# A change to a kernel

A Trainium2 kernel in raw Bass. Each change is traced through the code before it is run; then its result is given, and at the end why.

## The inputs

From the reference program:

~~~python
D_MODEL = 1024
BATCH = 1
SEQ = 512
DEPTH = 2
CHUNK = 64
Q_BLOCK = 128
A_HEADS = 8
A_HEAD_DIM = 64
A_WIDTH = A_HEADS * A_HEAD_DIM
IDX_HEADS = 8
IDX_DIM = 64
TOPK_MAX = 256
B_HEADS = 8
B_Q_LORA = 384
B_KV_LORA = 256
B_NOPE = 64
B_ROPE = 32
B_QK = B_NOPE + B_ROPE
B_V = 64
B_WIDTH = B_HEADS * B_V
ROPE_BASE = 10000.0
REL_BUCKETS = 32
REL_MAX_DIST = 128
D_FF = 2816
CONV_W = 3
EPS = 1e-6
IN_SIZES = (A_WIDTH, A_WIDTH, A_WIDTH,
            IDX_HEADS * IDX_DIM, IDX_DIM, IDX_HEADS,
            B_Q_LORA, B_KV_LORA, B_ROPE,
            D_MODEL, D_MODEL)
IN_COLS = 3 * A_WIDTH + IDX_HEADS * IDX_DIM + IDX_DIM + IDX_HEADS + B_Q_LORA + B_KV_LORA + B_ROPE + 2 * D_MODEL
DEPTH_2 = 1
HEAD_DIM = 64
DIL_PATTERNS = ((128, 1), (512, 4), (2048, 16))
DIL_BLOCK = 128
B_KV_HEADS = 2
B_GROUP = B_HEADS // B_KV_HEADS
CMP_LEN = 32
CMP_STRIDE = 16
CMP_HIDDEN = 128
SEL_BLOCK = 64
SEL_TOPN = 16
SEL_Q_CHUNK = 64
CMP_OVERLAP = (1.0, 2.0, 2.0, 2.0, 1.0)
WIN_LEN = 512
def setup_inputs(seed=0):
    out = dict(first_inputs(seed))
    for name, value in second_inputs(seed + 1).items():
        if name != "x":
            out[name + "_2"] = value
    return out
def setup_inputs(seed=0):
    import zlib
    import numpy as np
    out = dict(_drawn_inputs(seed))
    spreads = {}
    factors = {'rel_bias': 4.186,
     'norm_mix': 2.941,
     'a_q_norm': 8.0,
     'a_k_norm': 8.0,
     'b_cq_norm': 8.0,
     'b_ckv_norm': 8.0,
     'b_q_norm': 8.0,
     'b_k_norm': 8.0,
     'b_gate': 8.0,
     'conv_b': 4.359,
     'norm1_g_2': 8.0,
     'rel_bias_2': 5.532,
     'cmp_k_b1_2': 23.528,
     'cmp_v_b1_2': 64.0,
     'norm2_g_2': 4.819,
     'norm_f_g_2': 7.439}
    for name, (base, spread) in spreads.items():
        noise = np.random.default_rng([zlib.crc32(name.encode()), seed]).standard_normal(out[name].shape)
        drawn = base * np.exp(spread * noise) if base else spread * noise
        out[name] = jnp.asarray(drawn.astype(out[name].dtype))
    for name, factor in factors.items():
        out[name] = (out[name] * factor).astype(out[name].dtype)
    return out
~~~

## The kernel

This version passes the check below. Parts that the changes do not touch are left out, as marked.

~~~python
from contextlib import ExitStack
import numpy as np
import concourse.bass as bass
from concourse import mybir
F32 = mybir.dt.float32
F32R = mybir.dt.float32r
ALU = mybir.AluOpType
ACT = mybir.ActivationFunctionType
P = 128
S = 512
D = 1024
DC = D // P
LAYERS = 2
HEADS = 8
HD = 64
# ... lines 16 to 18 left out
QK, ROPE = 96, 32
FF = 2816
FC = FF // P
QB = S // P
NCMP = S // 16 - 1
EPS = 1e-6
GELU_C = (2 / np.pi) ** 0.5
NSMALL = 3
XPARTS = 4
BIG = 1e30
TAKEN, CLOSED = -3e38, -2e38
WT = 8
# ... lines 31 to 33 left out
ARENA = 54
WIN = 2 * P * 2 + P
PC_MIX = 0
# ... lines 37 to 66 left out
C_N = C_EPS + 1
W1_BLOCKS = dict(qi=32, misc=8, ki=8, cq=24, ckv=16, qa=32, ka=32, va=32, uqr=6, uqn=12, kn=8, fill=6, vb=8, merge=192,
                 out=64, up=352, down=176, pad=16)
W1_TILES = sum(W1_BLOCKS.values()) // WT
# ... lines 71 to 93 left out
    for n, key in enumerate(BESIDE_INDEX):
# ... lines 95 to 105 left out
    for part, (first, n) in enumerate(HALVES):
# ... lines 107 to 118 left out
    for part, (first, n) in enumerate(HALVES):
# ... lines 120 to 134 left out
NORMS_START = [("mix", DC)]
NORMS_1 = [("ffn", DC), ("next", DC)]
NORMS_2 = [("n2", DC), ("nf", DC)]
class Section:
# ... lines 139 to 142 left out
        count = {"v": 0, "a": 0}
        for n, (key, eng) in enumerate(tiles):
# ... lines 145 to 148 left out
        self.count = count
        self.norm_index = {k: n for n, (k, _) in enumerate(norms)}
        self.norms = len(norms)
        self.turns = len(items)
        self.pairs = len(items) // 2
        self.groups = len([0 for n in range(self.pairs) if closes(items[2 * n])])
        self.tile_done = sem(name + "tile_done")
        self.taken = {"v": sem(name + "tile_taken_v"), "a": sem(name + "tile_taken_a")}
        self.square_ready = sem(name + "square_ready")
        self.square_added = sem(name + "square_added")
        self.square_used = sem(name + "square_used")
        self.root_ready = sem(name + "root_ready")
        self.corrected = sem(name + "corrected")
# ... lines 162 to 171 left out
    def wait_done(self, eng, L, key):
        eng.wait_ge(self.tile_done, L * self.tiles + self.index[key] + 1)
    def wait_taken(self, eng, L, key):
        who, c = self.release[self.index[key]]
        eng.wait_ge(self.taken[who], L * self.count[who] + c)
# ... lines 177 to 183 stand in the diff
    with ExitStack() as ctx:
        def sb(name, shape, dt=F32):
            return ctx.enter_context(nc.sbuf_tensor(name, shape, dt))
        def sem(name):
            return ctx.enter_context(nc.semaphore(name))
# ... lines 189 to 193 left out
        cst = sb("cst", [P, C_N])
        p1 = sb("p1", [P, P1_N])
        p2 = sb("p2", [P, P2_N])
        pos = sb("pos", [P, 2, 16, 2], F32R)
        sq = sb("sq", [P, 3, S])
        rstd = sb("rstd", [P, S])
        rows_lo = sb("rows_lo", [P, S], F32R)
        spread_r = sb("spread_r", [P, 4 * P], F32R)
        newton = sb("newton", [P, S])
        work = sb("work", [P, 6, S])
        small = sb("small", [P, 128])
        tab = sb("tab", [32, 3 * HEADS])
        ident_r = sb("ident_r", [P, P], F32R)
        with nc.sbuf_tensor("arena", [P, ARENA, S], F32) as arena:
            pass
        arena_r = sb("arena_r", [P, ARENA, S], F32R)
        psum = [ctx.enter_context(nc.psum_tensor(f"out_tile{i}", [P, S], F32)) for i in range(4)]
        turn = [ctx.enter_context(nc.psum_tensor(f"turned{i}", [P, S], F32)) for i in range(2)]
        stat = [ctx.enter_context(nc.psum_tensor(f"stat{i}", [P, S], F32)) for i in range(2)]
        def chunks(first, n):
            return arena[:, first:first + n, :]
        def parts(hi, lo, step=1):
            def at(k, cols=slice(0, S), rows=slice(0, P)):
                return arena_r[rows, hi(k) if callable(hi) else hi + k * step, cols], \
                    arena_r[rows, lo(k) if callable(lo) else lo + k * step, cols]
            return at
        qa, ka, va, vb = chunks(0, 4), chunks(4, 4), chunks(8, 4), chunks(12, 4)
        h_mix = parts(16, 24)
        qn, qr, kn, kr = chunks(16, 4), chunks(20, 2), chunks(22, 4), chunks(26, 2)
        turned1 = chunks(28, 2 * SLOTS)
        qi, ki = chunks(32, 4), chunks(36, 1)
        misc, kr_all = chunks(37, 1), chunks(38, 1)
        rows_hi = arena_r[:, 39, :]
        cq, ckv = parts(40, 43), parts(46, 48)
# ... lines 228 to 231 left out
        mix_rstd = chunks(53, 1)
        y_a = parts(4, 0)
        y_b = parts(22, 16)
        h_ffn = parts(32, 40)
        merged = parts(lambda k: 8 + k, lambda k: 20 + k if k < 2 else 24 + k)
        hid = (0, 12)
        aq, ak, av, bq = chunks(0, 4), chunks(4, 4), chunks(8, 4), chunks(12, 4)
        kc, vc = parts(32, 34), parts(36, 38)
        gelu = parts(40, 42)
        k_cmp, v_cmp = chunks(44, 1), chunks(45, 1)
        gates = arena[:, 46, 0:QB * 24].rearrange("p (b n) -> p b n", n=24)
        ksl, kw, v2 = chunks(47, 2), chunks(49, 2), chunks(51, 2)
        turned2 = chunks(16, 2 * SLOTS)
# ... lines 245 to 252 stand in the diff
        cos, sin = cols(cst, C_COS, S), cols(cst, C_SIN, S)
        eps = cols(cst, C_EPS)
# ... lines 255 to 257 left out
        START = Section(sem, "start_", 1, [], NORMS_START, [])
        A = Section(sem, "one_", LAYERS, plan_first(), NORMS_1, ITEMS_1)
        B = Section(sem, "two_", 1, plan_second(), NORMS_2, ITEMS_2)
        landed = [sem(f"weights_landed{i}") for i in range(RING)]
        weights_begun = sem("weights_begun")
        load_x = [sem(f"load_x{i}") for i in range(XPARTS)]
        load_cst = sem("load_cst")
        load_p1 = sem("load_p1")
        load_p2 = sem("load_p2")
        load_small = sem("load_small")
        rows_done = sem("rows_done")
        rows_ready = sem("rows_ready")
        rows_kept = sem("rows_kept")
# ... lines 271 to 287 left out
        normed_hi = sem("normed_hi")
        h_ready = sem("h_ready")
# ... lines 290 to 293 left out
        hid_done = sem("hid_done")
# ... lines 295 to 306 left out
        def plain(eng):
            eng.sem_inc(waited, 1)
        @block.sync
        def _(sp):
            total = LAYERS * W1_TILES + W2_TILES
# ... lines 312 to 317 stand in the diff
                for s in range(RING):
                    sp.wait_ge(weights_split, i * RING + (s - RING + 1))
                    sp.dma_start(ring[:, s, :], stream[i * RING + s]).then_inc(landed[s], 16)
            for s in range(RING):
                sp.wait_ge(landed[s], 16 * (total // RING))
            for c in range(DC):
                sp.wait_ge(out_ready, c + 1)
                sp.dma_start(out_t[:, c, :], arena[:, c, :]).then_inc(out_done, 16)
            sp.wait_ge(out_done, 16 * DC)
        @block.tensor
        def _(pe):
            state = {"block": 0, "begin": False}
            def matmul(out, lhs, rhs, start, stop, **kw):
                for n, (l, r) in enumerate(((lhs[1], rhs[0]), (lhs[0], rhs[1]), (lhs[0], rhs[0]))):
                    ins = pe.matmul(out, l, r, start=start and n == 0, stop=stop and n == 2, **kw)
                    if state["begin"]:
                        ins.then_inc(weights_begun, 1)
                        state["begin"] = False
                return ins
            def stage(sec, L, tiles, base):
                def weight(i=None, per=0, wide=1):
                    b = state["block"]
                    state["block"] += wide
                    n, at = b // WT, slice(b % WT * P, (b % WT + wide) * P)
                    if b % WT == 0:
                        value = L * tiles + (base + n + 1)
                        if i is not None:
                            value = value + i * per
                        pe.wait_ge(weights_split, value)
                        state["begin"] = True
                    return w_hi[:, n % SPLIT, at], w_lo[:, n % SPLIT, at]
                def bank(key):
                    n = sec.tile_no(key)
                    if n >= 4:
                        eng, c = sec.release[n - 4]
                        pe.wait_ge(sec.taken[eng], L * sec.count[eng] + c)
                    return psum[n % 4]
                def linear(key, rhs, nk, m=P, ready=None, signal=h_ready):
                    ps = bank(key)
                    for k in range(nk):
                        w = weight()
                        if ready is not None:
# ... lines 360 to 365 stand in the diff
                            beside[k]()
                        w = weight(wide=4)
                        for b in range(QB):
                            ps = bank((name, b)) if k == 0 else psum[sec.tile_no((name, b)) % 4]
                            ins = matmul(ps[:, 0:width], lhs(k, slice(b * P, (b + 1) * P)), [part[:, 0:width] for part in w], start=(k == 0),
                                         stop=(k == nk - 1))
                            if k == nk - 1:
# ... lines 373 to 381 stand in the diff
                    for k in range(n):
# ... lines 383 to 412 left out
                def row_sums():
                    return latent_sums, head_sums, rope_sums, spread_rows
                def attention(score, values, turned, keys):
                    items, group = sec.items, 0
                    for i in range(sec.pairs + LAG_PV):
# ... lines 418 to 431 left out
                        if i >= LAG_PV:
# ... lines 433 to 439 left out
                            for k in range(nk):
                                for e in range(2):
                                    ins = pe.matmul(stat[group % 2][e * HD:(e + 1) * HD, b * P:(b + 1) * P],
                                                    values(pair[e], k),
                                                    turned[0:width, 2 * (m % SLOTS) + e, k * P:(k + 1) * P],
                                                    start=(opens(pair[0]) and k == 0),
                                                    stop=(closes(pair[0]) and k == nk - 1), skip_group_check=True)
# ... lines 447 to 474 stand in the diff
                A.wait_taken(pe, L, ("misc",))
                plain(pe)
                for b in range(QB):
                    ins = pe.transpose(ps[:, b * 32:(b + 1) * 32], misc[0:32, 0, b * P:(b + 1) * P], ident[0:32, 0:32])
                ins.then_inc(A.tile_done, 1)
                A.wait_taken(pe, L, ("ki",))
# ... lines 481 to 535 left out
                def score1(banks, pair):
# ... lines 537 to 560 left out
                    for e in range(2):
                        pe.matmul(banks[e][:, keys], ident_r[:, :], sel_r[:, b - 1, keys], start=False, stop=True)\
                          .then_inc(A.tile_done, 1)
# ... lines 564 to 567 left out
                pe.wait_ge(A.pv_taken, L * A.groups + A.groups)
                plain(pe)
# ... lines 570 to 597 stand in the diff
                    state["begin"] = False
                    pe.nop().then_inc(weights_begun, 1)
                pe.wait_ge(A.taken["a"], L * A.count["a"] + A.count["a"])
                pe.wait_ge(A.taken["v"], L * A.count["v"] + A.count["v"])
# ... lines 602 to 612 stand in the diff
                ps = bank(key)
                B.wait_taken(pe, 0, last)
                for k in range(16):
                    w = weight()
                    at = 2 * k % 16 * 32 + 2 * k // 16
# ... lines 618 to 672 left out
            pe.wait_ge(B.pv_taken, B.groups)
            plain(pe)
            linear_and_norm(lambda j: ("out", j), y_2, DC, "n2")
            for part, (first, n) in enumerate(HALVES):
                n0 = B.tile_no(("gate", first))
# ... lines 678 to 711 stand in the diff
                row = P * (WIN - 1)
                src = bass.AP(tensor=scratch.tensor, offset=t * HEADS * row + P - 1,
                              ap=[[WIN - 2, P], [row, HEADS], [1, S]])
                act.dma_start(dst[:, :, :], src).then_inc(signal, 16)
# ... lines 716 to 730 left out
            def row_root_of(L, norm, rows=P):
                n = ROW_NORMS.index(norm)
                act.wait_ge(row_used, L * len(SQUARES) + SQUARE_AT[dict(lat=("ckv", 1), qk=("ka", 3), b=("kn", 3))[norm]] + 1)
# ... lines 734 to 738 left out
                act.activation(newton[0:rows, :], rstd[0:rows, :], ACT.Square).then_inc(row_root, 1)
# ... lines 740 to 746 stand in the diff
                items = sec.items
                for n in range(len(items) + 2 * LAG_TURN):
# ... lines 749 to 754 left out
                    if n >= 2 * LAG_TURN:
# ... lines 756 to 760 left out
                        rows, w = (NCMP, P) if kind == "cmp" else (P, (b + 1) * P)
                        act.activation(turned[0:rows, m % (2 * SLOTS), 0:w], turn[m % 2][0:rows, 0:w], ACT.Copy)\
                           .then_inc(sec.turn_taken, 1)
            for k in range(DC):
# ... lines 765 to 775 stand in the diff
                    A.wait_done(act, L, key)
                    take(A, L, key, dst, rows)
# ... lines 778 to 782 left out
                    take_tile(("qi", c), qi[:, c, :])
                take_tile(("misc",), misc[0:96, 0, :], 96)
                take_tile(("ki",), ki[:, 0, :])
# ... lines 786 to 833 left out
                    n0 = A.tile_no(("up", 2 * first))
# ... lines 835 to 888 left out
        def _(dve):
            def took(ins, sec):
                ins.then_inc(sec.taken["v"], 1)
            def tile(sec, L, key):
                sec.wait_done(dve, L, key)
                return psum[sec.tile_no(key) % 4]
            def split(src, dst):
# ... lines 896 to 915 stand in the diff
                plain(dve)
                dve.scalar_tensor_tensor(out=t, in0=stat[ROW_STAT[norm]][0:rows, :], scalar=EPS, in1=t,
# ... lines 918 to 933 left out
                   .then_inc(spread_taken, 1)
# ... lines 935 to 941 stand in the diff
            def residual(sec, L, key, name=None):
                for j in range(DC):
# ... lines 944 to 962 stand in the diff
                    if i < sec.pairs:
                        for n in (2 * i, 2 * i + 1):
                            ps = tile(sec, L, ("score",) + items[n])
# ... lines 966 to 971 left out
                    if 1 <= i <= sec.pairs:
# ... lines 973 to 987 left out
                        dve.tensor_scalar(part, part, column, scale, ALU.mult,
                                          ALU.bypass if scale is None else ALU.mult).then_inc(sec.prob_odd, 1)
                    if i >= LAG_PV and closes(items[2 * (i - LAG_PV)]):
                        m = i - LAG_PV
                        kind, h, _ = items[2 * m]
                        dve.wait_ge(sec.pv_done, L * sec.pairs + m + 1)
                        split(stat[group % 2][:, :], target(kind, h // 2)).then_inc(sec.pv_taken, 1)
# ... lines 995 to 1009 stand in the diff
                    dve.tensor_scalar(p1[:, c:c + 1], p1[:, c:c + 1], factor, None, ALU.mult)
            dve.drain()
            dve.wait_ge(load_cst, 16)
# ... lines 1013 to 1024 stand in the diff
            dve.drain()
# ... lines 1026 to 1028 left out
            with dve.Fori(0, LAYERS) as L:
# ... lines 1030 to 1113 left out
                    kind, h, b = item
                    return maskb[:, (QB - 1 - b) * P:S] if kind == "b" else strips[:, h, (QB - 1 - b) * P:S]
# ... lines 1116 to 1122 stand in the diff
                                           ALU.mult), A)
                    A.wait_taken(dve, L, ("gb", j))
                    took(dve.tensor_tensor(work[:, 5, :], tile(A, L, ("pb", j))[:, :], work[:, 2 * (j % 2) + 1, :],
                                           ALU.mult), A)
# ... lines 1127 to 1134 left out
                for part, (first, n) in enumerate(HALVES):
                    n0 = A.tile_no(("up", 2 * first))
                    with dve.Fori(0, n // 2) as i:
# ... lines 1138 to 1155 left out
                                gated(0)
                        dve.drain()
# ... lines 1158 to 1166 stand in the diff
            for name, buf in (("kc", kc), ("vc", vc)):
                for g in range(2):
                    ps = tile(B, 0, (name, g))
                    places = []
                    for part in buf(g):
                        part = part.rearrange("p (r n) -> p r n", n=32)
# ... lines 1173 to 1208 left out
                took(dve.tensor_scalar(aq[:, c, :], tile(B, 0, ("aq", c))[:, :], -HD ** -0.5, None, ALU.mult), B)
            for c in range(4):
                took(dve.tensor_copy(ak[:, c, :], tile(B, 0, ("ak", c))[:, :]), B)
            for b in range(QB):
                took(dve.tensor_copy(av[:, b, :], tile(B, 0, ("av", b))[:, :]), B)
            for c in range(4):
                took(dve.tensor_scalar(bq[:, c, :], tile(B, 0, ("bq", c))[:, :], -HD ** -0.5, None, ALU.mult), B)
# ... lines 1216 to 1233 left out
            for part, (first, n) in enumerate(HALVES):
                n0 = B.tile_no(("gate", first))
                a0 = B.release[n0][1] - 1
                with dve.Fori(0, n // 2) as i:
                    for s in (1, 3):
                        dve.wait_ge(B.tile_done, i * 4 + (n0 + s + 1))
                        dve.wait_ge(B.taken["a"], i * 2 + (a0 + s // 2 + 1))
                        t = work[:, s - 1:s, :]
                        took(dve.tensor_tensor(t, psum[(n0 + s) % 4][:, :].unsqueeze(1), t, ALU.mult), B)
                        dve.drain()
# ... lines 1244 to 1253 stand in the diff
            def split_tile(number, s, arrived, reused):
# ... lines 1255 to 1327 left out
    nf = np.maximum(n, 1).astype(np.float32)
# ... lines 1329 to 1335 left out
def _constants():
# ... lines 1337 to 1359 left out
    dist = S - 1 - np.arange(WIN)
# ... lines 1361 to 1370 stand in the diff
    for g in range(0, P, 32):
# ... lines 1372 to 1378 left out
def _blocks(w, order="col", width=P):
    k = w.shape[0] // P
    n = -(-w.shape[1] // width)
    out = np.zeros((n, k, P, P), w.dtype)
    for j in range(n):
        part = w[:, j * width:(j + 1) * width]
        out[j, :, :, :part.shape[1]] = part.reshape(k, P, part.shape[1])
# ... lines 1386 to 1399 stand in the diff
def _columns(v):
    return v.reshape(-1, P).T
def _stream(a):
    parts = []
    for l in range(LAYERS):
        z = a["w_in"][l]
        sizes = (512, 512, 512, 512, 64, 8, QL, KVL, ROPE, D, D)
# ... lines 1407 to 1422 stand in the diff
    aq, ak, av, bq, kc, vc, ksl, vsl, kw, vw, gl = np.split(z, np.cumsum(sizes)[:-1], axis=1)
# ... lines 1424 to 1433 stand in the diff
    assert b.shape[0] == WT * (LAYERS * W1_TILES + W2_TILES)
# ... lines 1435 to 1444 left out
        for gain, plain, turned in ((a["b_q_norm"][l], PC_BQ, PC_BQR), (a["b_k_norm"][l], PC_BK, PC_BKR)):
# ... lines 1446 to 1456 left out
def kernel(**inputs):
# ... lines 1458 to 1460 left out
    par1, par2 = _parameters(a)
    consts, rows32, rows8 = _constants()
# ... lines 1463 to 1474 left out
    nc = bacc.Bacc("TRN2", target_bir_lowering=False, num_devices=1)
# ... lines 1476 to 1482 stand in the diff
    return np.ascontiguousarray(got.transpose(2, 1, 0)).reshape(1, S, D)
~~~

## The check

Each version is built for the chip and then run in the instruction-level simulator with its race detector on. The run must end, and the outputs must be finite and agree with the reference within bounds. A version can fail by a data race, a semaphore race, a deadlock, NaN or inf, wrong values, a read of memory that it has not written, or a refusal by the build. The simulator fills memory that was never written with NaN and refuses most reads of bytes that still belong to an earlier tile.

## Change 1, to the kernel above

~~~diff
--- before.py
+++ after.py
@@ -177,7 +177,9 @@
     def wait_summed(self, eng, L, name):
         eng.wait_ge(self.square_used, L * self.norms + self.norm_index[name] + 1)
     def wait_added(self, eng, L, name, k):
-        eng.wait_ge(self.square_added, L * self.norms * (DC - 1) + (self.norm_index[name] * (DC - 1) + k))
+        eng.wait_ge(self.square_added, L * self.norms * (DC - 2) + (self.norm_index[name] * (DC - 2) + k))
+    def wait_square(self, eng, L, name, k):
+        eng.wait_ge(self.square_ready, L * self.norms * DC + (self.norm_index[name] * DC + k + 1))
 def cols(ap, first, n=1):
     return ap[:, first:first + n]
 def two_blocks_kernel(nc, x_t, stream, par1, par2, consts, rows32, rows8, tables, spread, out_t, rows, scratch):
@@ -245,8 +247,10 @@
         strips_b = chunks(32, 8)
         y_2 = parts(4, lambda k: k if k < 4 else 8 + k)
         onehot = arena[0:32, 44:47, :].rearrange("p a b -> p (a b)")
-        rowmask = arena[0:HEADS, 47:51, :].rearrange("p a b -> p (a b)")
-        biasrow = arena[0:HEADS, 0:4, :].rearrange("p a b -> p (a b)")
+        rowmask = arena[0:2 * HEADS, 47:50, :].rearrange("p a b -> p (a b)")
+        biasrow = arena[0:2 * HEADS, 0:3, :].rearrange("p a b -> p (a b)")
+        bias_parts = ((stat[1], 0, HEADS, 0, 0, S), (psum[2], 0, 2 * HEADS, HEADS, WIN, S),
+                      (psum[3], 0, HEADS, 0, S, WIN - S), (psum[3], WIN - S, 2 * HEADS, HEADS, WIN + S, WIN - S))
         ident = cols(cst, C_ID, P)
         ones = cols(cst, C_ONE, P)
         perm = cols(cst, C_PERM, P)
@@ -312,6 +316,7 @@
             for i in range(XPARTS):
                 part = slice(i * DC // XPARTS, (i + 1) * DC // XPARTS)
                 sp.dma_start(x[:, part, :], x_t[:, part, :]).then_inc(load_x[i], 16)
+            sp.dma_start(cst[:, :], consts).then_inc(load_cst, 16)
             for s in range(RING):
                 sp.dma_start(ring[:, s, :], stream[s]).then_inc(landed[s], 16)
             with sp.Fori(1, total // RING) as i:
@@ -360,6 +365,16 @@
                             pe.wait_ge(signal, ready + (k + 1))
                         ins = matmul(ps[0:m, :], (w[0][:, 0:m], w[1][:, 0:m]), rhs(k), start=(k == 0), stop=(k == nk - 1))
                     ins.then_inc(sec.tile_done, 1)
+                def linear_pair(keys, rhs, nk, ready=None, signal=h_ready):
+                    banks = [bank(key) for key in keys]
+                    for k in range(nk):
+                        for ps in banks:
+                            w = weight()
+                            if ready is not None and ps is banks[0]:
+                                pe.wait_ge(signal, ready + (k + 1))
+                            ins = matmul(ps[:, :], w, rhs(k), start=(k == 0), stop=(k == nk - 1))
+                            if k == nk - 1:
+                                ins.then_inc(sec.tile_done, 1)
                 def token_major(name, lhs, nk, width=S, beside=None):
                     for k in range(nk):
                         if beside is not None and k in beside:
@@ -373,9 +388,13 @@
                                 ins.then_inc(sec.tile_done, 1)
                 def norm_sum(name):
                     m = sec.norm_index[name]
-                    sec.wait_added(pe, L, name, DC - 1)
+                    sec.wait_added(pe, L, name, DC - 2)
                     plain(pe)
-                    pe.matmul(stat[m % 2][:, :], ones, newton[:, :], start=True, stop=True).then_inc(sec.square_used, 1)
+                    pe.matmul(stat[m % 2][:, :], ones, newton[:, :], start=True, stop=False)
+                    sec.wait_square(pe, L, name, DC - 1)
+                    plain(pe)
+                    pe.matmul(stat[m % 2][:, :], ones, sq[:, (DC - 1) % 3, :], start=False, stop=True)\
+                      .then_inc(sec.square_used, 1)
                 def row_wait(key):
                     pe.wait_ge(row_square, L * len(SQUARES) + SQUARE_AT[key] + 1)
                 def latent_sums(name, n, g):
@@ -447,28 +466,27 @@
                             ins.then_inc(sec.pv_done, 1)
                             group += closes(pair[0])
                 def linear_and_norm(key, rhs, nk, name, ready=None, signal=None):
-                    for j in range(DC):
-                        linear(key(j), rhs, nk, ready=ready if j == 0 else None, signal=signal)
-                    norm_sum(name)
-                return weight, bank, linear, token_major, norm_sum, attention, linear_and_norm, row_sums()
-            pe.wait_ge(load_small, 16 * NSMALL)
-            for t in range(3):
-                for c, width in enumerate((S, WIN - S)):
-                    n = 2 * t + c
-                    if n >= 4:
-                        pe.wait_ge(rows_ready, n - 3)
-                    at = (t > 0) * WIN + c * S
-                    pe.matmul(psum[n % 4][0:HEADS, 0:width], tab[:, t * HEADS:(t + 1) * HEADS],
-                              onehot[:, at:at + width], start=True, stop=True).then_inc(rows_done, 1)
-            pe.wait_ge(rows_ready, 6)
+                    linear_pair((key(0), key(1)), rhs, nk, ready=ready, signal=signal)
+                    for j in range(2, DC):
+                        linear(key(j), rhs, nk)
+                    if name is not None:
+                        norm_sum(name)
+                return weight, bank, (linear, linear_pair), token_major, norm_sum, attention, linear_and_norm, row_sums()
             pe.wait_ge(load_cst, 16)
             stage(START, 0, 0, 0)[4]("mix")
+            pe.wait_ge(load_small, 16 * NSMALL)
+            for bank, to, rows_n, table, at, width in bias_parts:
+                pe.matmul(bank[0:rows_n, to:to + width], tab[:, table:table + rows_n], onehot[:, at:at + width],
+                          start=True, stop=True).then_inc(rows_done, 1)
             with pe.Fori(0, LAYERS) as L:
                 state["block"] = 0
-                weight, bank, linear, token_major, norm_sum, attention, linear_and_norm, sums = stage(A, L, W1_TILES, 0)
+                weight, bank, lines, token_major, norm_sum, attention, linear_and_norm, sums = stage(A, L, W1_TILES, 0)
+                linear, linear_pair = lines
                 latent_sums, head_sums, rope_sums, spread_rows = sums
-                for c in range(4):
-                    linear(("qi", c), h_mix, DC, ready=L * 3 * DC if c == 0 else None)
+                linear_pair((("qi", 0), ("qi", 1)), h_mix, DC, ready=L * 3 * DC)
+                pe.wait_ge(rows_ready, len(bias_parts))
+                for c in range(2, 4):
+                    linear(("qi", c), h_mix, DC)
                 linear(("misc",), h_mix, DC, m=96)
                 linear(("ki",), h_mix, DC)
                 ps = bank(("wi",))
@@ -570,28 +588,30 @@
                 for j in range(DC):
                     linear(("pa", j), y_a, 4)
                     linear(("pb", j), y_b, 4)
-                    linear(("ga", j), h_ffn, DC, ready=L * 3 * DC + DC if j == 0 else None)
-                    linear(("gb", j), h_ffn, DC)
+                    if j == 0:
+                        linear_pair((("ga", j), ("gb", j)), h_ffn, DC, ready=L * 3 * DC + DC)
+                    else:
+                        linear(("ga", j), h_ffn, DC)
+                        linear(("gb", j), h_ffn, DC)
                 linear_and_norm(lambda j: ("out", j), merged, DC, "ffn", L * DC, merged_done)
                 for part, (first, n) in enumerate(HALVES):
                     n0 = A.tile_no(("up", 2 * first))
                     v0, at = A.release[n0][1], state["block"]
                     with pe.Fori(0, n // 2) as i:
-                        for s in range(4):
-                            pe.wait_ge(A.taken["v"], L * A.count["v"] + i * 4 + (v0 + s - 4))
+                        for s in (0, 2):
+                            pe.wait_ge(A.taken["v"], L * A.count["v"] + i * 4 + (v0 + s - 3))
                             for k in range(DC):
-                                w = weight(i, 4)
-                                if part == 0 and s == 0:
-                                    pe.wait_ge(h_ready, L * 3 * DC + (2 * DC + k + 1))
-                                ins = matmul(psum[(n0 + s) % 4][:, :], w, h_ffn(k), start=(k == 0), stop=(k == DC - 1))
-                            ins.then_inc(A.tile_done, 1)
+                                for e in range(2):
+                                    w = weight(i, 4)
+                                    if part == 0 and s == 0 and e == 0:
+                                        pe.wait_ge(h_ready, L * 3 * DC + (2 * DC + k + 1))
+                                    ins = matmul(psum[(n0 + s + e) % 4][:, :], w, h_ffn(k), start=(k == 0),
+                                                 stop=(k == DC - 1))
+                                    if k == DC - 1:
+                                        ins.then_inc(A.tile_done, 1)
                     state["block"] = at + 2 * n * DC
-                    if part == 0:
-                        for j in range(DC):
-                            linear(("down", part, j), parts(*hid), n, ready=L * FC + first if j == 0 else None,
-                                   signal=hid_done)
-                    else:
-                        linear_and_norm(lambda j: ("down", 1, j), parts(*hid), n, "next", L * FC + first, hid_done)
+                    linear_and_norm(lambda j: ("down", part, j), parts(*hid), n, "next" if part == 1 else None,
+                                    L * FC + first, hid_done)
                 A.wait_done(pe, L, ("down", 1, DC - 1))
                 for _ in range(W1_BLOCKS["pad"] // WT):
                     weight(wide=WT)
@@ -602,11 +622,11 @@
                 pe.wait_ge(A.corrected, L * A.norms + A.norms)
                 pe.wait_ge(A.turn_taken, L * A.turns + A.turns)
             state["block"] = 0
-            weight, bank, linear, token_major, norm_sum, attention, linear_and_norm, _ = stage(B, 0, 0, LAYERS * W1_TILES)
-            for name in ("kc", "vc"):
-                for g in range(2):
-                    first = name == "kc" and g == 0
-                    linear((name, g), h_mix, DC, ready=LAYERS * 3 * DC if first else None)
+            weight, bank, lines, token_major, norm_sum, attention, linear_and_norm, _ = stage(B, 0, 0, LAYERS * W1_TILES)
+            linear, linear_pair = lines
+            linear_pair((("kc", 0), ("kc", 1)), h_mix, DC, ready=LAYERS * 3 * DC)
+            for g in range(2):
+                linear(("vc", g), h_mix, DC)
             def both(src, at):
                 return [arena_r[:, first:first + 2, at:at + 32] for first in src]
             for key, src, last in ((("hk",), (32, 34), ("kc", 1)), (("hv",), (36, 38), ("vc", 1))):
@@ -678,34 +698,31 @@
                 v0, a0, at = B.release[n0 + 1][1] - 1, B.release[n0][1] - 1, state["block"]
                 pe.wait_ge(B.taken["v"], v0)
                 with pe.Fori(0, n // 2) as i:
-                    for s in range(4):
-                        eng, c = ("a", a0) if s % 2 == 0 else ("v", v0)
-                        pe.wait_ge(B.taken[eng], i * 2 + (c + s // 2 - 1))
+                    for s in (0, 2):
+                        pe.wait_ge(B.taken["a"], i * 2 + (a0 + s // 2 - 1))
+                        pe.wait_ge(B.taken["v"], i * 2 + (v0 + s // 2 - 1))
                         for k in range(DC):
-                            w = weight(i, 4)
-                            if part == 0 and s == 0:
-                                pe.wait_ge(h_ready, LAYERS * 3 * DC + DC + k + 1)
-                            ins = matmul(psum[(n0 + s) % 4][:, :], w, h_ffn(k), start=(k == 0), stop=(k == DC - 1))
-                        ins.then_inc(B.tile_done, 1)
+                            for e in range(2):
+                                w = weight(i, 4)
+                                if part == 0 and s == 0 and e == 0:
+                                    pe.wait_ge(h_ready, LAYERS * 3 * DC + DC + k + 1)
+                                ins = matmul(psum[(n0 + s + e) % 4][:, :], w, h_ffn(k), start=(k == 0),
+                                             stop=(k == DC - 1))
+                                if k == DC - 1:
+                                    ins.then_inc(B.tile_done, 1)
                 state["block"] = at + 2 * n * DC
-                if part == 0:
-                    for j in range(DC):
-                        linear(("down", part, j), parts(*hid), n, ready=LAYERS * FC + first if j == 0 else None,
-                               signal=hid_done)
-                else:
-                    linear_and_norm(lambda j: ("down", 1, j), parts(*hid), n, "nf", LAYERS * FC + first, hid_done)
+                linear_and_norm(lambda j: ("down", part, j), parts(*hid), n, "nf" if part == 1 else None,
+                                LAYERS * FC + first, hid_done)
         @block.scalar
         def _(act):
-            for dst, src in ((onehot[:, 0:2 * WIN], rows32), (tab[:, :], tables), (rowmask[:, 0:3 * WIN], rows8)):
+            for dst, src in ((onehot[:, 0:2 * WIN], rows32), (tab[:, :], tables), (rowmask[:, 0:2 * WIN], rows8)):
                 act.dma_start(dst, src).then_inc(load_small, 16)
-            act.dma_start(cst[:, :], consts).then_inc(load_cst, 16)
+            act.dma_start(p1[:, :], par1).then_inc(load_p1, 16)
             act.dma_start(spread_in, spread).then_inc(load_spread, 16)
-            act.dma_start(p1[:, :], par1).then_inc(load_p1, 16)
             act.dma_start(p2[:, :], par2).then_inc(load_p2, 16)
-            act.wait_ge(load_cst, 16)
             def repeat_rows(t):
                 act.dma_start(scratch[t].rearrange("h (r m) -> r h m", r=P),
-                              rows[:, t * WIN:t * WIN + WIN - 1].unsqueeze(0).to_broadcast([P, HEADS, WIN - 1]))\
+                              rows[t * HEADS:(t + 1) * HEADS, 0:WIN - 1].unsqueeze(0).to_broadcast([P, HEADS, WIN - 1]))\
                    .then_inc(rows_out, 16)
             def load_strips(dst, t, signal):
                 act.wait_ge(rows_out, 16 * (t + 1))
@@ -740,7 +757,7 @@
             def norm_upper(base, dst):
                 for k in range(DC):
                     act.wait_ge(normed, base + (k + 1))
-                    act.activation(dst(k)[0], work[:, k % 3, :], ACT.Copy).then_inc(normed_hi, 1)
+                    act.activation(dst(k)[0], turn[k % 2][:, :], ACT.Copy).then_inc(normed_hi, 1)
             def take(sec, L, key, dst, rows=P):
                 act.activation(dst, psum[sec.tile_no(key) % 4][0:rows, :], ACT.Copy).then_inc(sec.taken["a"], 1)
             def attention(sec, L, turned, width):
@@ -765,11 +782,13 @@
                 if k % (DC // XPARTS) == 0:
                     act.wait_ge(load_x[k // (DC // XPARTS)], 16)
                 square(START, 0, "mix", k, x[:, k, :])
+            act.wait_ge(load_cst, 16)
             root(START, 0, "mix", D)
             norm_upper(0, h_mix)
-            act.wait_ge(rows_ready, 6)
-            act.dma_start(rows, biasrow[:, 0:3 * WIN]).then_inc(rows_kept, 16)
-            act.wait_ge(rows_kept, 16)
+            act.wait_ge(rows_ready, len(bias_parts))
+            act.dma_start(rows[0:HEADS, :], biasrow[0:HEADS, 0:WIN]).then_inc(rows_kept, 16)
+            act.dma_start(rows[HEADS:3 * HEADS, :], biasrow[:, WIN:2 * WIN]).then_inc(rows_kept, 16)
+            act.wait_ge(rows_kept, 32)
             repeat_rows(0)
             with act.Fori(0, LAYERS) as L:
                 def take_tile(key, dst, rows=P):
@@ -896,20 +915,18 @@
                 dve.tensor_copy(dst[0], src)
                 dve.drain()
                 return dve.tensor_tensor(dst[1], src, dst[0].bitcast(F32), ALU.subtract)
-            def inverse_root(sec, L, name, dim, dst=None):
+            def inverse_root(sec, L, name, dim):
                 m = sec.norm_index[name]
-                estimate, t = rstd[:, :], newton[:, :]
-                dst = estimate if dst is None else dst
+                ps = stat[m % 2][:, :]
                 dve.wait_ge(sec.root_ready, L * sec.norms + m + 1)
                 plain(dve)
-                dve.scalar_tensor_tensor(out=t, in0=stat[m % 2][:, :], scalar=dim * EPS, in1=t,
-                                         op0=ALU.add, op1=ALU.mult)
-                dve.drain()
-                dve.tensor_scalar(t, t, -0.5 / dim, 1.5, ALU.mult, ALU.add)
-                dve.drain()
-                dve.tensor_tensor(dst, estimate, t, ALU.mult).then_inc(sec.corrected, 1)
-                dve.drain()
-                return dst
+                dve.scalar_tensor_tensor(out=ps, in0=ps, scalar=dim * EPS, in1=newton[:, :], op0=ALU.add, op1=ALU.mult)
+                dve.drain()
+                dve.tensor_scalar(ps, ps, -0.5 / dim, 1.5, ALU.mult, ALU.add)
+                dve.drain()
+                dve.tensor_tensor(ps, ps, rstd[:, :], ALU.mult).then_inc(sec.corrected, 1)
+                dve.drain()
+                return ps
             def row_inverse_root(L, norm, rows=P):
                 t, upper, lower = newton[0:rows, :], rows_hi[0:rows, :], rows_lo[0:rows, :]
                 dve.wait_ge(row_root, L * len(ROW_NORMS) + ROW_NORMS.index(norm) + 1)
@@ -935,7 +952,7 @@
             def add_square(sec, L, name, k):
                 if k < 1:
                     return
-                dve.wait_ge(sec.square_ready, L * sec.norms * DC + (sec.norm_index[name] * DC + k + 1))
+                sec.wait_square(dve, L, name, k)
                 dve.tensor_tensor(newton[:, :], sq[:, 0, :] if k == 1 else newton[:, :], sq[:, k % 3, :], ALU.add)\
                    .then_inc(sec.square_added, 1)
                 dve.drain()
@@ -944,19 +961,19 @@
                     took(dve.tensor_tensor(x[:, j, :], tile(sec, L, key(j))[:, :], x[:, j, :], ALU.add), sec)
                     if name:
                         add_square(sec, L, name, j - 1)
-                if name:
-                    add_square(sec, L, name, DC - 1)
-            def norm_input(base, gain, scale, dst):
+            def norm_input(base, gain, scale, dst, keep=None):
                 for k in range(DC + 1):
                     if k < DC:
-                        if k >= 3:
+                        if k >= 2:
                             dve.drain()
-                        dve.scalar_tensor_tensor(out=work[:, k % 3, :], in0=x[:, k, :], scalar=gain(k), in1=scale,
+                        dve.scalar_tensor_tensor(out=turn[k % 2][:, :], in0=x[:, k, :], scalar=gain(k), in1=scale,
                                                  op0=ALU.mult, op1=ALU.mult).then_inc(normed, 1)
+                    elif keep is not None:
+                        dve.tensor_copy(keep, scale)
                     if k >= 1:
                         hi, lo = dst(k - 1)
                         dve.wait_ge(normed_hi, base + k)
-                        dve.tensor_tensor(lo, work[:, (k - 1) % 3, :], hi.bitcast(F32), ALU.subtract).then_inc(h_ready, 1)
+                        dve.tensor_tensor(lo, turn[(k - 1) % 2][:, :], hi.bitcast(F32), ALU.subtract).then_inc(h_ready, 1)
             def attention(sec, L, bias, width, gate, target):
                 items, group = sec.items, 0
                 for i in range(sec.pairs + LAG_PV):
@@ -995,15 +1012,16 @@
                         group += 1
             def p1col(L, c, rows=P):
                 return p1[0:rows, bass.ds(L * PC_N + c, 1)]
-            dve.wait_ge(load_small, 16 * NSMALL)
-            for t in range(3):
-                for c, w in enumerate((S, WIN - S)):
-                    n = 2 * t + c
-                    at = t * WIN + c * S
-                    dve.wait_ge(rows_done, n + 1)
-                    dve.scalar_tensor_tensor(out=biasrow[:, at:at + w], in0=psum[n % 4][0:HEADS, 0:w], scalar=-1.0,
-                                             in1=rowmask[:, at:at + w], op0=ALU.mult, op1=ALU.add).then_inc(rows_ready, 1)
+            for k in range(DC - 1):
+                add_square(START, 0, "mix", k)
             dve.wait_ge(load_p1, 16)
+            scale = inverse_root(START, 0, "mix", D)
+            norm_input(0, lambda k: cols(p1, PC_MIX + k), scale, h_mix, mix_rstd[:, 0, :])
+            for n, (bank, to, rows_n, table, at, width) in enumerate(bias_parts):
+                dve.wait_ge(rows_done, n + 1)
+                dve.scalar_tensor_tensor(out=biasrow[0:rows_n, at:at + width], in0=bank[0:rows_n, to:to + width], scalar=-1.0,
+                                         in1=rowmask[0:rows_n, at:at + width], op0=ALU.mult, op1=ALU.add)\
+                   .then_inc(rows_ready, 1)
             for l in range(LAYERS):
                 for c, factor in ((PC_AQ, -HD ** -0.5), (PC_BQ, -QK ** -0.5), (PC_BQR, -QK ** -0.5)):
                     c += l * PC_N
@@ -1013,12 +1031,6 @@
             dve.tensor_copy(ident_r[:, :], ident)
             dve.wait_ge(load_spread, 16)
             dve.tensor_copy(spread_r[:, :], spread_in)
-            for i in range(XPARTS):
-                dve.wait_ge(load_x[i], 16)
-            for k in range(DC):
-                add_square(START, 0, "mix", k)
-            inverse_root(START, 0, "mix", D, dst=mix_rstd[:, 0, :])
-            norm_input(0, lambda k: cols(p1, PC_MIX + k), mix_rstd[:, 0, :], h_mix)
             dve.wait_ge(load_p2, 16)
             for twice in range(2):
                 dve.tensor_copy(pos[:, 0, :, twice], p2[:, P2_POS:P2_POS + 16])
@@ -1116,7 +1128,9 @@
                 dve.wait_ge(strips_ready, L * 3 + 3)
                 attention(A, L, bias1, lambda item: (item[2] + 1) * P, lambda item: None,
                           lambda kind, c: (y_a if kind == "a" else y_b)(c))
-                norm_input(L * 3 * DC + DC, lambda k: p1col(L, PC_MIX + k), mix_rstd[:, 0, :], h_ffn)
+                dve.tensor_copy(stat[0][:, :], mix_rstd[:, 0, :])
+                dve.drain()
+                norm_input(L * 3 * DC + DC, lambda k: p1col(L, PC_MIX + k), stat[0][:, :], h_ffn)
                 for j in range(DC):
                     A.wait_taken(dve, L, ("ga", j))
                     took(dve.tensor_tensor(work[:, 4, :], tile(A, L, ("pa", j))[:, :], work[:, 2 * (j % 2), :],
@@ -1158,9 +1172,8 @@
                         gated(1)
                     residual(A, L, lambda j: ("down", part, j), "next" if part == 1 else None)
                 dve.drain()
-                inverse_root(A, L, "next", D, dst=mix_rstd[:, 0, :])
                 norm_input(L * 3 * DC + 3 * DC, lambda k: p1[:, bass.ds(L * PC_N + (PC_N + PC_MIX + k), 1)],
-                           mix_rstd[:, 0, :], h_mix)
+                           inverse_root(A, L, "next", D), h_mix, mix_rstd[:, 0, :])
             for e in range(2):
                 for part in gelu(e):
                     dve.memset(part.bitcast(F32), 0.0)
@@ -1244,10 +1257,10 @@
                         split(t, [arena_r[:, bass.ds(i * 2 + (h + s // 2), 1), :] for h in hid]).then_inc(hid_done, 1)
                 residual(B, 0, lambda j: ("down", part, j), "nf" if part == 1 else None)
             dve.drain()
-            inverse_root(B, 0, "nf", D)
+            last = inverse_root(B, 0, "nf", D)
             for k in range(DC):
                 dve.scalar_tensor_tensor(out=arena[:, k, :], in0=x[:, k, :], scalar=cols(p2, P2_NF + k),
-                                         in1=rstd[:, :], op0=ALU.mult, op1=ALU.mult)\
+                                         in1=last, op0=ALU.mult, op1=ALU.mult)\
                    .then_inc(out_ready, 1)
         @block.gpsimd
         def _(pool):
@@ -1361,10 +1374,10 @@
     onehot = np.zeros((32, 2 * WIN), np.float32)
     onehot[_bucket_one(-dist), np.arange(WIN)] = 1
     onehot[_bucket_two(np.maximum(dist, 0)), WIN + np.arange(WIN)] = 1
-    mask = np.zeros((HEADS, 3 * WIN), np.float32)
+    mask = np.zeros((2 * HEADS, 2 * WIN), np.float32)
     times = (dist <= 128).astype(int) + (dist % 4 == 0) + (dist % 16 == 0)
-    mask[:, WIN:2 * WIN] = np.where((dist >= 0) & (times > 0), -np.log(np.maximum(times, 1)), BIG)
-    mask[:, 2 * WIN:] = np.where(dist >= 0, 0, BIG)
+    mask[:HEADS, WIN:] = np.where((dist >= 0) & (times > 0), -np.log(np.maximum(times, 1)), BIG)
+    mask[HEADS:, WIN:] = np.where(dist >= 0, 0, BIG)
     return c, onehot, mask
 def _spreads():
     t = np.zeros((P, 4 * P), np.float32)
@@ -1386,14 +1399,22 @@
     if order == "row":
         out = out.transpose(1, 0, 2, 3)
     return out.reshape(n * k, P, P)
-def _interleave(*parts):
-    return np.concatenate([p.reshape(DC, -1, P, P) for p in parts], axis=1).reshape(-1, P, P)
+def _paired(blocks, k):
+    first = blocks[:2 * k].reshape(2, k, P, P).transpose(1, 0, 2, 3).reshape(-1, P, P)
+    return np.concatenate([first, blocks[2 * k:]])
+def _merge(pa, pb, ga, gb):
+    out = []
+    for j in range(DC):
+        pa_j, pb_j, ga_j, gb_j = (b.reshape(DC, -1, P, P)[j] for b in (pa, pb, ga, gb))
+        gates = np.concatenate([ga_j, gb_j])
+        out += [pa_j, pb_j, _paired(gates, DC) if j == 0 else gates]
+    return np.concatenate(out)
 def _ffn(first, second, down):
     out = []
     for at, n in HALVES:
         c = slice(at * P, (at + n) * P)
-        pair = [_blocks(w[:, c]).reshape(n, -1, P, P) for w in (first, second)]
-        out += [np.concatenate(pair, axis=1).reshape(-1, P, P), _blocks(down[c])]
+        pair = [_blocks(w[:, c]).reshape(n, DC, 1, P, P) for w in (first, second)]
+        out += [np.concatenate(pair, axis=2).reshape(-1, P, P), _paired(_blocks(down[c]), n)]
     return out
 def _twice(w):
     return np.concatenate([w, w], axis=1)
@@ -1407,16 +1428,16 @@
         qa, ka, va, qi, ki, wi, cq, ckv, kr, ga, gb = np.split(z, np.cumsum(sizes)[:-1], axis=1)
         mixed = np.zeros((D, P), z.dtype)
         mixed[:, 0:8], mixed[:, 64:96] = wi, kr
-        parts += [_blocks(qi), _blocks(mixed), _blocks(_twice(ki)), _blocks(cq), _blocks(ckv), _blocks(qa), _blocks(ka),
+        parts += [_paired(_blocks(qi), DC), _blocks(mixed), _blocks(_twice(ki)), _blocks(cq), _blocks(ckv), _blocks(qa), _blocks(ka),
                   _blocks(va, "row")]
         uq = a["b_w_uq"][l].reshape(QL, HEADS, QK)
         parts += [_blocks(uq[:, :, HD:].reshape(QL, -1)), _blocks(uq[:, :, :HD].reshape(QL, -1))]
         ukv = a["b_w_ukv"][l].reshape(KVL, HEADS, 2, HD)
         parts += [_blocks(ukv[:, :, 0].reshape(KVL, -1)), np.zeros((W1_BLOCKS["fill"], P, P), z.dtype),
                   _blocks(ukv[:, :, 1].reshape(KVL, -1), "row")]
-        parts += [_interleave(_blocks(a["w_proj_a"][l]), _blocks(a["w_proj_b"][l]), _blocks(ga), _blocks(gb))]
+        parts += [_merge(_blocks(a["w_proj_a"][l]), _blocks(a["w_proj_b"][l]), _blocks(ga), _blocks(gb))]
         up = a["w_up"][l]
-        parts += [_blocks(a["w_out"][l])] + _ffn(up[:, :FF], up[:, FF:], a["w_down"][l])
+        parts += [_paired(_blocks(a["w_out"][l]), DC)] + _ffn(up[:, :FF], up[:, FF:], a["w_down"][l])
         parts += [np.zeros((W1_BLOCKS["pad"], P, P), z.dtype)]
     z = a["w_in_2"][0]
     sizes = (512, 512, 512, 512, 128, 128, 128, 128, 128, 128, 24)
@@ -1424,10 +1445,10 @@
     def groups(w):
         return np.concatenate([_blocks(_twice(w[:, g * HD:(g + 1) * HD])) for g in range(2)])
     w2k, w2v = a["cmp_k_w2_2"][0], a["cmp_v_w2_2"][0]
-    parts += [groups(kc), groups(vc), a["cmp_k_w1_2"][0].reshape(16, P, P), a["cmp_v_w1_2"][0].reshape(16, P, P)]
+    parts += [_paired(groups(kc), DC), groups(vc), a["cmp_k_w1_2"][0].reshape(16, P, P), a["cmp_v_w1_2"][0].reshape(16, P, P)]
     parts += [_twice(w2k)[None], _twice(w2v)[None], np.zeros((W2_BLOCKS["padw"], P, P), z.dtype)]
     parts += [groups(ksl), groups(kw), _blocks(np.concatenate([vsl, vw, gl, np.zeros((D, P), z.dtype)], axis=1), "row")]
-    parts += [_blocks(aq), _blocks(ak), _blocks(av, "row"), _blocks(bq), _blocks(a["w_out_2"][0])]
+    parts += [_blocks(aq), _blocks(ak), _blocks(av, "row"), _blocks(bq), _paired(_blocks(a["w_out_2"][0]), DC)]
     parts += _ffn(a["w_gate_2"][0], a["w_up_2"][0], a["w_down_2"][0])
     parts += [np.zeros((W2_BLOCKS["pad"], P, P), z.dtype)]
     b = np.concatenate(parts)
@@ -1476,7 +1497,7 @@
     args = [nc.dram_tensor(k, v.shape, F32, kind="ExternalInput").ap() for k, v in arrays.items()]
     out = nc.dram_tensor("out_t", (P, DC, S), F32, kind="ExternalOutput").ap()
     scratch = nc.dram_tensor("bias_rows", (3, HEADS, P * (WIN - 1)), F32, kind="Internal").ap()
-    rows = nc.dram_tensor("bias_kept", (HEADS, 3 * WIN), F32, kind="Internal").ap()
+    rows = nc.dram_tensor("bias_kept", (3 * HEADS, WIN), F32, kind="Internal").ap()
     two_blocks_kernel(nc, *args, out, rows, scratch)
     r = run_bass_kernel_spmd(nc, [arrays], core_ids=[0])
     got = r.results[0]["out_t"]
~~~

### Trace

1. Hunks in order.
- `wait_added` counts DC-2 adds per norm; new `wait_square`.
- `rowmask`, `biasrow`: 16 rows, 3 chunks; `bias_parts` names stat[1], psum[2], psum[3] twice.
- SP loads `cst`.
- PE: `linear_pair`; `norm_sum` in two matmuls; bias matmuls after the START norm; `qi`, `ga/gb` j=0, up, gate, `out`, `down`, `kc` paired.
- ACT: `load_cst` wait later, `norm_upper` reads `turn`, rows kept by two DMAs.
- DVE: `inverse_root` in place in stat, `norm_input` through `turn`, START norm before bias, stat[0] copy before the first `h_ffn`.
- Host: mask, `_paired`, `_merge`, `_ffn`, `rows` shape.

2. Do the add counts match? `add_square` returns for k<1. START runs k=0..6, giving adds 1..6 = 6. `residual` calls j-1 = -1..6, also 6. DC-2 = 6, and `norm_sum` waits for 6, then for square 7 by `wait_square`. Closed.

3. Is sq slot 7%3 = 1 overwritten while PE reads it? PE's second matmul raises `square_used`, and the ACT root that follows must have the sum it reads from stat. The body of `square` and of `root` is left out. DVE's `root_ready` wait follows that root, so later writes of `newton` follow PE's read. The matmuls accumulate with start True then False into one bank, with no other start there between them.

4. In-place root. `scalar_tensor_tensor(out=ps, in0=ps, in1=newton)`: one PSUM input, fp32 output; then `tensor_scalar` on ps; then `ps * rstd`, again one PSUM input. The Trainium skill's PSUM page allows VectorE one PSUM tensor input and 4-byte writes. Each step is followed by `dve.drain()`. The hidden "ffn" and "n2" calls must use the return value, which no visible old call did; this cannot be read.

5. `norm_input` through two banks. k=0 writes turn[0]. k=1 writes turn[1], waits `normed_hi` base+1, reads turn[0]. k=2 drains, then writes turn[0]: ACT's read of it ended (base+1), and DVE's own read is drained. k=7 writes turn[1] after base+6. k=8 copies `scale` to `keep`, waits base+8, reads turn[1]. ACT reads turn[k%2] while DVE works on the other bank. Inputs are x in SBUF and scale in PSUM; then turn in PSUM and hi in SBUF: legal.

6. Is `turn` free then? Before the first `h_ffn`, DVE waited for the last `pv_done`; PE's PV reads `turned`, which ACT fills from `turn`. Afterward PE waits all eight `h_ready` before the next attention. Both directions are ordered, subject to the omitted PV wait lines.

7. stat[0] copy after A's attention. Is another accumulator there? DVE has waited for every pair's `pv_done`, and the copy follows DVE's own reads on the same queue. With two heads per group and two kinds of eight heads there would be 8 groups, the last in stat[1]; the drain inside its `split` then retires the read of stat[0]. The item list is left out. PE next writes stat[0] in the "ffn" `norm_sum`, after eight `h_ready` values from reads of stat[0].

8. "next" leaves its scale in stat[1]; the keep copy precedes the eighth `h_ready` on the FIFO queue, and PE waits for that before later row sums. `mix_rstd` is thus written before the next layer's copy reads it.

9. START inputs. DVE lost its `load_x` waits. ACT waits each `load_x[i]` before squaring, and DVE waits `root_ready`, so x is ordered. `rowmask` follows `rows_done`, which follows PE's `load_small` wait of 48. p1 has its wait. `cst` is waited for by PE, by ACT before `root`, and by DVE before `ident`. `spread_in` is now read after `h_mix` (16..31) is written; its location is left out.

10. Bias geometry. WIN = 640, S = 512, so the tail is 128. Part 0: table 0:8, onehot 0:512. Part 1: table 8:24, onehot 640:1152, 16 rows. Part 2: 512:640. Part 3: 1152:1280, in psum[3] columns 128:256. `biasrow` needs 1280 of 1536. Mask rows 0..7 beyond WIN hold table 1's, rows 8..15 table 2's. `rows` gets 8+16 rows of 640; `repeat_rows(t)` reads rows 8t..8t+7. `rows_kept` is waited for at 32, the full total.

11. Does DVE read psum[3] while PE writes it? DVE part 2 needs `rows_done` 3 and reads columns 0:128; part 3 fills columns 128:256 of the same bank with no wait between them. The skill's PSUM page says such accesses collide by bank and quadrant even at disjoint columns, and no semaphore orders this pair. Do they coincide? PE issues the four matmuls back to back after the START sum and `load_small`. DVE must first go through the ACT root, `inverse_root`, eight rounds of `norm_input` with ACT handshakes, and bias parts 0 and 1. Small loads are issued at the start, beside 2 MiB of x. The fourth matmul (128 columns) should be long finished. The bytes are disjoint, so a byte-based race test finds nothing; a bank-based test over all schedules would.

12. Reuse of those banks: `qi` 0 and 1 use psum[0], psum[1]; `pe.wait_ge(rows_ready, 4)` precedes `qi` 2. stat[1] is guarded by the same line. DVE's bias loop does not wait for `qi`, so no cycle.

13. Paired weights. `_paired` turns (2,k) into (k,2), and `linear_pair` reads k then bank. `_merge` pairs only j=0's gates, as PE does. `_ffn` gives (n, DC, 2), matching c, k, e. An iteration takes 4·8 = 32 blocks = 4 tiles, matching `weight(i, 4)`. `out`, `down`, `qi`, `kc` are paired on both sides, `vc` on neither.

14. Bank waits. A: tile s+1 needs v0+4i+s+1-4 = v0+4i+s-3, as written. B: both tiles have s//2, so a0+s//2-1 and v0+s//2-1 stand. i=0 retains the initial `v0` wait. Could the pair starve? For s=0 at i, tiles s=0,1 of i-1 must be taken, and PE has already issued s=2,3 of i-1. `out` 0,1 wait for pa7, pb7, taken before `merged_done` 8. `down` 0,1 wait for up tiles whose products precede the `hid_done` waits. `tile_done` rises for e=0, then e=1, in tile order.

15. Forecast. No certain fault stands. The riskiest new access is psum[3], shared by two bias parts; no line orders it, only the long DVE path before the read and disjoint bytes keep it apart. Next comes `turn`, closed by `dve.wait_ge(normed_hi, base + k)` and the drain from k=2. A pass is expected; a bank conflict is the main alternative.

Verdict before the run: it passes the check (chance of passing: 68 in 100).

### Result

The version failed with a data race.

~~~text
PsumBankConflict: PSUM bank conflict (core 0): DVE READ(out_tile3) and the earlier PE WRITE(out_tile3) both use PSUM bank 3, partitions 0-31, and nothing orders them: the earlier instruction is PE instruction #6 and engine DVE is only synchronized with PE instructions through #5.
Prior Instruction I-140 :  PE Matmult out=[dt.float32@out_tile3_set+128:[[512, 16], [1, 128]]] in=[dt.float32@arena_set+23680:[[27648, 32], [1, 128]], dt.float32@tab_set+8:[[24, 32], [1, 16]]] start_tensor_calc=True stop_tensor_calc=True tile_size=(32, 32) tile_position=(0, 0)  update:S[rows_done]++1
Current Instruction I-10054 : DVE TensorScalarPtr wait:S[rows_done]>=3 out=[dt.float32@arena_set+512:[[27648, 8], [1, 128]]] in=[dt.float32@out_tile3_set:[[512, 8], [1, 128]], -1, dt.float32@arena_set+24576:[[27648, 8], [1, 128]]] op0=AluOpType.mult reverse0=False op1=AluOpType.add reverse1=False apply_transpose=False is_tensor_scalar_addr=False is_scalar_tensor_tensor=True is_tensor_tensor_scan=False negate_second_output=False  update:S[rows_ready]++1
~~~

## Trying a fix

Step 11 found this fault: PE #6, Matmult I-140 into out_tile3+128, is part 3, while DVE I-10054 reads part 2 after rows_done>=3, covering PE only through #5. Part 2 must await all four matmuls; no other bank recurs in bias_parts.

~~~diff
--- before.py
+++ after.py
@@ -1019,5 +1019,5 @@
             norm_input(0, lambda k: cols(p1, PC_MIX + k), scale, h_mix, mix_rstd[:, 0, :])
             for n, (bank, to, rows_n, table, at, width) in enumerate(bias_parts):
-                dve.wait_ge(rows_done, n + 1)
+                dve.wait_ge(rows_done, n + 1 if n < 2 else len(bias_parts))
                 dve.scalar_tensor_tensor(out=biasrow[0:rows_n, at:at + width], in0=bank[0:rows_n, to:to + width], scalar=-1.0,
                                          in1=rowmask[0:rows_n, at:at + width], op0=ALU.mult, op1=ALU.add)\
~~~

Part 2 now reads psum[3] only after rows_done reaches 4, so the fourth matmul has finished. That matmul's start clears status bits but leaves columns 0:128 intact. No cycle arises, because the four PE matmuls wait for load_small and the START sum, not for bias reads. The remaining risk is a second fault that the early stop hid, such as the stat[0] copy, turn reuse or spread_in, whose location is left out. Chance of passing: 80 in 100.

The patched version passed the check.

The run confirms the cause. The patch cures the fault: only part 2 gains an increment to wait for; parts 0, 1 and 3 wait as before. The possible overlap of part 2's read with the fourth matmul is given up. "Part 2 must await all four matmuls" is too strict: the fourth matmul could instead wait for part 2's read, `rows_ready` at 3, or write to a separate, guarded bank. No other printed place shows the slip; the patched version was not run on a chip.

## Why change 1 failed

The rule is in the Trainium skill's PSUM page: accesses by two engines have to be ordered by bank and quadrant, disjoint columns included.

Before the change the first four bias matmuls had a bank each, `psum[n % 4]`, and the fifth and sixth waited for `rows_ready` at `n - 3`, so DVE had finished with the bank.

On a chip an overlap in time would raise `PSUM_COLLISION` and corrupt reads, by the same page. The long DVE path makes an overlap improbable, but no line excludes it; not run.

The trace in hindsight. Step 11 found the exact pair and misjudged it. It weighed how long the DVE path is, and then wrote "The bytes are disjoint, so a byte-based race test finds nothing; a bank-based test over all schedules would". Elapsed time is not an order. The check names a race detector, and step 15 itself names a bank conflict as the main alternative, so a wait for three of four increments was enough to decide. Step 15 repeats the error: it says "no line orders it" and still states "No certain fault stands". Its "disjoint bytes keep it apart" is false by the page that step 11 cites.

Step 10's geometry and step 12's guard hold, but `pe.wait_ge(rows_ready, len(bias_parts))` covers the later reuse of the banks, not part 2's read against the fourth matmul.

To carry over. When a change packs two matmul outputs into one PSUM bank, check that each access by another engine to the bank and quadrants they write is ordered, before or after, against each of the two writes; disjoint columns and elapsed time give no order.
